# A change to a kernel

A Trainium2 kernel in raw Bass. Each change is traced through the code before it is run; then its result is given, and at the end why.

## The inputs

From the reference program:

~~~python
D_MODEL = 1024
BATCH = 1
SEQ = 1024
DEPTH = 1
DEC_BATCH = 1
DEC_SEQ = 1024
PAST_LEN = 128
GRID_W = 64
D_ATTN = D_MODEL // 2
HEAD_DIM = 64
N_Q_HEADS = D_ATTN // HEAD_DIM
N_KV_HEADS = 2
Q_PER_KV = N_Q_HEADS // N_KV_HEADS
KV_WIDTH = N_KV_HEADS * HEAD_DIM
Q_BLOCK = 128
ROPE_THETA = 10000.0
ROPE_SECTION = HEAD_DIM // 2
QK_EPS = 1e-6
D_LRU = D_MODEL - D_ATTN
N_LRU_HEADS = 8
LRU_HEAD_DIM = D_LRU // N_LRU_HEADS
CONV_WIDTH = 4
CONV_LEFT = CONV_WIDTH // 2
LRU_C = 8.0
D_MIX = D_ATTN + D_LRU
D_IN_PROJ = D_ATTN + 2 * KV_WIDTH + 2 * D_LRU
N_GROUPS = 4
EXPERTS_PER_GROUP = 4
N_EXPERTS = N_GROUPS * EXPERTS_PER_GROUP
TOP_K = 2
D_EXPERT = 256
LN_EPS = 1e-5
DEEPNORM_ALPHA = (2.0 * DEPTH) ** 0.25
DEEPNORM_BETA = (8.0 * DEPTH) ** -0.25
kernel_name = 'hymba_rglru_axial_gqa_hmoe_encoder'
~~~

The reference program's inputs, by name, type and shape:

~~~text
x_prompt: float32 [1, 1024, 1024]
x_sample: float32 [1, 1024, 1024]
ln_in_g: float32 [1024]
ln_in_b: float32 [1024]
w_in: float32 [1, 1024, 1792]
conv_w: float32 [1, 4, 512]
conv_b: float32 [1, 512]
lru_wa: float32 [1, 2, 8, 64, 64]
lru_ba: float32 [1, 2, 8, 64]
lru_wx: float32 [1, 2, 8, 64, 64]
lru_bx: float32 [1, 2, 8, 64]
lru_lambda: float32 [1, 2, 512]
q_norm_g: float32 [1, 64]
k_norm_g: float32 [1, 64]
attn_out_g: float32 [1, 512]
lru_out_g: float32 [1, 512]
w_out: float32 [1, 1024, 1024]
ln1_g: float32 [1, 1024]
ln1_b: float32 [1, 1024]
router_wg: float32 [1, 1024, 4]
router_bg: float32 [1, 4]
router_we: float32 [1, 1024, 4, 4]
router_be: float32 [1, 4, 4]
exp_w1: float32 [1, 16, 1024, 256]
exp_w3: float32 [1, 16, 1024, 256]
exp_w2: float32 [1, 16, 256, 1024]
ln2_g: float32 [1, 1024]
ln2_b: float32 [1, 1024]
~~~

## The kernel

This version passes the check below. Parts that the changes do not touch are left out, as marked.

~~~python
import math
from contextlib import ExitStack, contextmanager
import concourse.bass as bass
from concourse import mybir
F32 = mybir.dt.float32
BF16 = mybir.dt.bfloat16
F32R = mybir.dt.float32r
I32 = mybir.dt.int32
U32 = mybir.dt.uint32
ALU = mybir.AluOpType
ACT = mybir.ActivationFunctionType
AX = mybir.AxisListType.X
P = 128
D = 1024
KD = D // P
SEQS = 2
SEQ = 1024
T = SEQS * SEQ
NT = T // P
TPS = SEQ // P
CH = 256
# ... lines 22 to 24 left out
NQ = 8
# ... lines 26 to 32 left out
FT = LW // P
# ... lines 34 to 81 left out
def build(nc, x, ln_in_g, ln_in_b, w_in, conv_w, conv_b, lru_wa, lru_ba, lru_wx, lru_bx, lru_lambda,
# ... lines 83 to 87 left out
    q_dram = nc.dram_tensor("q_dram", (NT, P, NQ * P), F32, kind="Internal").ap()
# ... lines 89 to 93 left out
    with ExitStack() as whole:
# ... lines 95 to 98 left out
        with ExitStack() as kept:
# ... lines 100 to 105 left out
            lru_sums = sb("lru_sums", [P, SEQS * FT, TPS])
# ... lines 107 to 170 left out
def project_xy(nc, x, ln_g, ln_b, w_in, ident, identr, xc_dram, y_dram, k_hi, k_lo, v_all, wq_raw, wq_hi, raw, wq_lo,
               spare, h_dram, ht_hi_dram, ht_lo_dram, lru_vectors, lru_rows, quarter_decay, nhalf_decay,
               router, r_w, w_r, ln_rows):
    with ExitStack() as ctx:
        sb = lambda n, s, d=F32: ctx.enter_context(nc.sbuf_tensor(n, s, d))
        ps = lambda n, s, d=F32: ctx.enter_context(nc.psum_tensor(n, s, d))
# ... lines 177 to 192 left out
        ht = [v_all[:, j * TPS:(j + 1) * TPS, :].rearrange("p t n -> p (t n)") for j in range(2)]
# ... lines 194 to 245 left out
        def _(sp):
# ... lines 247 to 257 left out
            for t in range(2, NT):
# ... lines 259 to 262 left out
                if t == TPS:
                    sp.dma_start(wq_raw[:, 0:KD - K_LATE, 0:QKVW], wq_rows[:, 0:KD - K_LATE]).then_inc(wq_in[0], 16)
                if t == TPS + 2:
# ... lines 266 to 317 left out
        def _(act):
            def split(b):
                cols = slice(b * BW, (b + 1) * BW)
                act.wait_ge(w_in_sem[b], 16)
                act.activation(w_hi[:, :, cols], raw[:, :, cols], ACT.Copy).then_inc(hi_made, 1)
# ... lines 323 to 327 left out
            def turn(c):
                u = c % 2
                for j in range(2):
# ... lines 331 to 335 left out
                    act.activation(t_hi[u][:, j], tps[j][:], ACT.Copy).then_inc(hi_done, 1)
# ... lines 337 to 346 left out
            def evict(c, f):
                n = NF * c + f
                if f < FT:
# ... lines 350 to 352 left out
                    act.activation(xw[:, f, HALO:HALO + CH], acc[f % ACCS][:, 0:CH], ACT.Copy).then_inc(acc_free, 1)
# ... lines 354 to 375 left out
            def store_conv(c):
                a, b = span(c)
                first = c * CH - 1
                act.wait_ge(conv_done, FT * (c + 1))
                act.dma_start(xc_dram[:, :, first + a:first + b].rearrange("f p t -> p f t"), xo[c % 2][:, :, a:b])\
                   .then_inc(xc_stored[c % 2], 16)
            split(0)
            turn(0)
            for b in range(1, NB):
                split(b)
# ... lines 386 to 389 left out
            for c in range(NC):
                for f in range(NF):
# ... lines 392 to 406 left out
                    if c == NC - 1 and f < FT:
                        for k in (2 * f, 2 * f + 1):
# ... lines 409 to 412 left out
                            act.activation(wq_hi[:, k, 0:QKVW], wq_raw[:, k, 0:QKVW], ACT.Copy).then_inc(wq_made, 1)
                        if f == FT - 1:
                            act.wait_ge(router_made, 2)
                            act.activation(wq_hi[:, :, QKVW:], r_w[:, :, 0, :], ACT.Copy).then_inc(wq_made, 1)
# ... lines 417 to 426 left out
        def _(dve):
# ... lines 428 to 430 left out
            def split(f):
                cols = slice(f * P, (f + 1) * P)
                dve.wait_ge(hi_made, f * NB // NF + 1)
                dve.tensor_tensor(w_lo[:, :, cols], raw[:, :, cols], w_hi[:, :, cols].bitcast(F32), ALU.subtract)\
                   .then_inc(lo_made, 1)
# ... lines 436 to 468 left out
            def conv(c, f):
# ... lines 470 to 472 left out
                for n, w in enumerate((0, 1, 3)):
# ... lines 474 to 513 left out
            split(0)
            turn(0, 1)
            split(1)
            split(2)
            split(3)
            norms(1)
            split(4)
            split(5)
            gain(1)
            split(6)
            split(7)
# ... lines 525 to 550 left out
def load_router(nc, sp, router_wg, router_we, ln1_g, ln1_b, r_w, ln1_cols, loaded):
    with nc.allow_non_contiguous_dma("router columns and small per-feature vectors"):
        sp.dma_start(r_w[:, :, 0, 0:G], router_wg[0].rearrange("(k p) g -> p k g", p=P)).then_inc(loaded, 16)
        sp.dma_start(r_w[:, :, 0, G:RW], router_we[0].rearrange("(k p) g e -> p k (g e)", p=P)).then_inc(loaded, 16)
        for n, src in enumerate((ln1_g, ln1_b)):
            sp.dma_start(ln1_cols[:, n, :], src[0].rearrange("(k p) -> p k", p=P)).then_inc(loaded, 16)
def load_lru_rows(nc, sp, lru_ba, lru_bx, lru_lambda, lam, gb, loaded):
    with nc.allow_non_contiguous_dma("small per-feature vectors"):
        sp.dma_start(lam[:], lru_lambda[0].rearrange("d (f p) -> p d f", p=P)).then_inc(loaded, 16)
        for n, src in enumerate((lru_ba, lru_bx)):
# ... lines 561 to 563 left out
def qkv_lru(nc, raw, w_hi, w_lo, spare, q_g, k_g, rope, ident, identr, ht_hi_dram, ht_lo_dram, k_hi, k_lo, v_all, q_dram,
            lru_wa, lru_wx, xc_dram, y_dram, lru_dram, gb, quarter_decay, nhalf_decay, lru_sums, w_out, r_w, w_r, h_dram,
            small_rooms):
    with ExitStack() as ctx:
        sb = lambda n, s, d=F32: ctx.enter_context(nc.sbuf_tensor(n, s, d))
        ps = lambda n, s, d=F32: ctx.enter_context(nc.psum_tensor(n, s, d))
        sem = ctx.enter_context(semaphores(nc, "b_"))
        SUMS = 800
        UNITS = [(s, f) for s in range(SEQS) for f in range(FT)]
        NU = len(UNITS)
        TILES = [NT - 1, NT - 2] + list(range(NT - 2))
        turned_last = lambda t: [v[:, 1, :].rearrange("p (j k n) -> p j k n", j=2, k=KD)[:, t % 2] for v in (k_hi, k_lo)]
        GROUPS = [[0]] + [[2 * g - 1, 2 * g] for g in range(1, NU)] + [[NT - 1]]
        NG = 4
        GH = 2 * NG
        hr, k_st, g_b, (ss, ms, tmp, rs), wo_late = small_rooms
        gtab = sb("rope_gain", [P, 2, TPS, 2, HD])
# ... lines 581 to 586 left out
        def room(n):
            nonlocal taken
            taken += n
            return flat[:, taken - n:taken]
        sq = [room(QKW) for u in range(2)]
        rb = [room(QKW) for u in range(2)]
        xr = [room(QKW) for u in range(2)]
        both_rt = room(2 * QKW)
        rt = [both_rt[:, u * QKW:(u + 1) * QKW] for u in range(2)]
# ... lines 596 to 601 stand in the diff
        ys = sb("lru_y", [P, SEQ])
        xc = [sb(f"xc{j}", [P, SEQ]) for j in range(2)]
        r = [sb(f"lru_r{j}", [P, 2, SEQ]) for j in range(2)]
        i = spare[:, 0:2 * SEQ].rearrange("p (d t) -> p d t", d=2)
        th = sb("lru_th", [P, 2, SEQ])
        pj = [ps(f"pj{u}", [P, 1024]) for u in range(2)]
        tr = [ps(f"tr{j}", [P, 4, P], F32R) for j in range(2)]
        gp = [ps(f"gp{j}", [P, 512]) for j in range(2)]
# ... lines 610 to 616 stand in the diff
        scaled = sem("q_gain_scaled")
        rows_in = sem("qk_rows_loaded")
        tab_in = sem("rope_loaded")
        c_in = [sem(f"tile_loaded{u}") for u in range(2)]
        tables = sem("rope_tables_made")
        dve_link = sem("dve_link_b")
        pj_done = sem("pj_done")
        sq_done = sem("sq_done")
        ss_done = sem("ss_done")
        v_done = sem("v_done")
# ... lines 627 to 634 left out
        tr_free = sem("qk_transposed_read")
        q_stored = sem("q_stored")
# ... lines 637 to 640 left out
        gates_done = sem("gates_done")
# ... lines 642 to 653 left out
        last_sums = sem("last_sums_done")
        wo_in = [sem(f"w_out_loaded{n}") for n in range(len(WO_LOADS))]
# ... lines 656 to 664 left out
        def _(sp):
            def load_c(t):
                u = t % 2
                if t >= 4:
                    sp.wait_ge(pj_done, t - 1)
                for dst, src in ((c_hi, ht_hi_dram), (c_lo, ht_lo_dram)):
                    sp.dma_start(dst[u][:].rearrange("p k t -> p (k t)").bitcast(F32), src[TILES[t]]).then_inc(c_in[u], 16)
# ... lines 672 to 674 left out
            def load_x(n):
                if n >= 2:
                    sp.wait_ge(gates_done, GH * (n - 1))
                    sp.wait_ge(ix_done, n - 1)
                sp.dma_start(xc[n % 2][:], unit(xc_dram, n)).then_inc(x_in[n % 2], 16)
            def load_y(n):
                if n:
                    sp.wait_ge(lru_stored, 16 * n)
                    sp.wait_ge(squared, n)
                sp.dma_start(ys[:], unit(y_dram, n)).then_inc(y_in, 16)
            def store(n):
                sp.wait_ge(out_done, n + 1)
                sp.dma_start(unit(lru_dram, n), ys[:]).then_inc(lru_stored, 16)
# ... lines 688 to 692 left out
            for n, src in enumerate((lru_wa, lru_wx)):
                for d in range(2):
                    for c in range(2):
                        part = src[0, d].rearrange("(f c) i j -> c i f j", c=2)[c]
                        sp.dma_start(gw[c * LHD:(c + 1) * LHD, :, 2 * d + n, c * LHD:(c + 1) * LHD], part)\
                          .then_inc(gw_in, 16)
            load_x(1)
            load_c(2)
            load_y(0)
            for g in range(1, len(GROUPS)):
                if 2 * g + 1 < NT:
                    load_c(2 * g + 1)
                if g + 1 < NU:
# ... lines 706 to 719 stand in the diff
                        sp.dma_start(h_dram.rearrange("(t p) n -> p t n", p=P)[:, :, D:], hr[:]).then_inc(hr_stored, 16)
                store(g - 1)
                if g < NU:
                    load_y(g)
            sp.wait_ge(lru_stored, 16 * NU)
# ... lines 725 to 735 stand in the diff
                u = t % 2
                c = (c_hi[u], c_lo[u]) if t >= 2 else turned_last(TILES[t])
                if t >= 2:
                    pe.wait_ge(c_in[u], 32 * (t // 2))
                    pe.wait_ge(v_done, t - 1)
                for a, b in ((0, QW), (QW, NQW)):
# ... lines 742 to 750 stand in the diff
            def turn_w(n):
                pair, i = n // 4, n % 4
                for load, (a, b) in enumerate(WO_LOADS):
                    if i == 0 and 2 * pair <= a < 2 * pair + 2:
                        pe.wait_ge(wo_in[load], 16)
                if n < 2:
                    pe.wait_ge(sig_done, GH * NU)
                else:
                    pe.wait_ge(wo_read, n - 1)
                for j in range(4):
                    at = (2 * i + j // 2) * P
                    last = pe.transpose(gp[n % 2][:, j * P:(j + 1) * P], wo[2 * pair + j % 2][:, at:at + P], ident[:])
                last.then_inc(wo_turned, 1)
            def times_w(n):
                pair, i = n // 4, n % 4
                pe.wait_ge(wo_read, n + 1)
                if n == 0:
                    pe.wait_ge(v_done, NT - 1)
                for j in range(2):
                    last = pe.matmul(pj[0][0:RW, 2 * P * pair:2 * P * (pair + 1)], r_w[:, 2 * i + j, 0, :],
                                     wo_t[n % 2][:, 2 * P * j:2 * P * (j + 1)], start=i + j == 0, stop=i == 3 and j == 1)
                last.then_inc(wo_times, 1)
            def turn_r(half):
                pe.wait_ge(wr_read, half + 1)
                if half == 0:
                    pe.wait_ge(v_done, NT)
                for j in range(4):
                    k = 4 * half + j
                    last = pe.transpose(pj[1][:, k * RW:(k + 1) * RW], th[0:RW, half, j * P:(j + 1) * P], ident[0:RW, 0:RW])
                last.then_inc(wr_turned, 1)
            def back(t, uses):
                u = t % 2
                pe.wait_ge(lo_done, t + 1)
                for use in (3 * t + part for part in uses):
                    if use >= 2:
                        pe.wait_ge(tr_free, use - 1)
                    for j in range(4):
                        if use < 3 * t + 2:
                            src = q_st[u][:, 4 * (use - 3 * t) + j]
                        else:
                            src = k_st[u][:, j // NKV, j % NKV]
                        last = pe.transpose(tr[use % 2][:, j, :], src.rearrange("p c d -> p (c d)"), identr[:])
                    last.then_inc(tr_done, 1)
            def gates(n, pair):
                s, f = UNITS[n]
                pe.wait_ge(x_in[n % 2], 16 * (n // 2) + 16)
                if n == 0:
                    pe.wait_ge(gw_in, 128)
                for b in (2 * pair, 2 * pair + 1):
                    if GH * n + b >= 2:
                        pe.wait_ge(sig_done, GH * n + b - 1)
                    pe.matmul(gp[b % 2][:], gw[:, f, 2 * (b // 2 % 2) + b // 4, :], xc[n % 2][:, b % 2 * 512:(b % 2 + 1) * 512],
                              start=True, stop=True).then_inc(gates_done, 1)
# ... lines 804 to 841 stand in the diff
            def keep_sums(n, u):
                return act.activation(lru_sums[:, n, :], pj[u][:, SUMS:SUMS + TPS], ACT.Copy)
            def squares_of_output(n):
                act.wait_ge(out_done, n + 1)
                act.activation(r[n % 2][:, 1], ys[:], ACT.Square).then_inc(squared, 1)
            def square(t, unit=None):
                u = t % 2
                act.wait_ge(pj_done, t + 1)
                if t >= 2:
                    act.wait_ge(ss_done, t - 1)
                act.activation(sq[u], pj[u][:, 0:QKW], ACT.Square).then_inc(sq_done, 1)
                if t >= 2:
                    act.wait_ge(a_done, t - 1)
                    act.wait_ge(b_done, t - 1)
                act.activation(xr[u], pj[u][:, 0:QKW], ACT.Copy).then_inc(copied, 1)
                if unit is not None:
                    keep_sums(unit, u)
                act.activation(hr[:, TILES[t], :], pj[u][:, QKVW:NQW], ACT.Copy).then_inc(hr_done, 1)
                act.activation(v_all[:, TILES[t], :], pj[u][:, QKW:QKVW], ACT.Copy).then_inc(v_done, 1)
            def split(t):
                u = t % 2
                act.wait_ge(rt_done, t + 1)
                if t >= 2:
                    act.wait_ge(tr_done, 3 * (t - 1))
                rows = by_head(rt[u])
                act.activation(q_st[u][:, :, 0, :], rows[:, 0:NQ, :], ACT.Copy)
# ... lines 868 to 882 stand in the diff
                act.activation(k_hi[:, :, cols], tr[use % 2][:, 0:NKV, :].bitcast(F32), ACT.Copy)
                act.activation(k_lo[:, :, cols], tr[use % 2][:, NKV:, :].bitcast(F32), ACT.Copy)\
                   .then_inc(tr_free, 1)
            def read_w(n):
                act.wait_ge(wo_turned, n + 1)
                if n >= 2:
                    act.wait_ge(wo_times, n - 1)
                act.activation(wo_t[n % 2][:, 0:512], gp[n % 2][:], ACT.Copy).then_inc(wo_read, 1)
            def read_r(half):
                act.wait_ge(wo_times, UNITS_W // 2 * (half + 1))
                if half == 0:
                    act.wait_ge(product_done, NU)
                act.activation(th[0:RW, half, 0:512], pj[0][0:RW, half * 512:(half + 1) * 512], ACT.Copy).then_inc(wr_read, 1)
            def tanh_table():
                act.wait_ge(ones_made, 1)
                act.activation(warm[:], ones[:, 0:1], ACT.Tanh)
            def gate_tanhs(n, pair):
                s, f = UNITS[n]
                of_input, d = pair // 2, pair % 2
                dst = i if of_input else r[n % 2]
                if of_input and n:
                    act.wait_ge(scans_done, n)
                if not of_input and n >= 2:
                    act.wait_ge(out_done, n - 1)
                for b in (2 * pair, 2 * pair + 1):
                    act.wait_ge(gates_done, GH * n + b + 1)
                    act.activation(dst[:, d, b % 2 * 512:(b % 2 + 1) * 512], gp[b % 2][:], ACT.Tanh,
                                   bias=gb[:, 2 * d + of_input, f:f + 1], scale=0.5).then_inc(sig_done, 1)
            def decays(n):
                s, f = UNITS[n]
                a = r[n % 2]
                act.wait_ge(sig_done, GH * n + 4)
                if n:
                    act.wait_ge(product_done, n)
                for d in range(2):
                    quarter = quarter_decay[:, d, f:f + 1]
                    act.activation(th[:, d], a[:, d], ACT.Tanh, bias=quarter, scale=quarter).then_inc(th_done, 1)
                act.wait_ge(th_done, 2 * n + 2)
                for d in range(2):
                    nhalf = nhalf_decay[:, d, f:f + 1]
# ... lines 923 to 977 stand in the diff
            act.wait_ge(q_stored, 16 * NT)
        @block.vector
        def _(dve):
            link = Chain(dve, dve_link)
            def gated_x(n):
                dve.wait_ge(sig_done, GH * n + GH)
                dve.wait_ge(x_in[n % 2], 16 * (n // 2) + 16)
                dve.scalar_tensor_tensor(i, i, 1.0, xc[n % 2][:].unsqueeze(1).broadcast_to([P, 2, SEQ]),
                                         ALU.add, ALU.mult).then_inc(ix_done, 1)
# ... lines 987 to 1009 left out
            def roots(group):
                dve.wait_ge(ss_done, group[-1] + 1)
                if group[0]:
                    dve.wait_ge(xr_done, group[0])
                part = slice(0, 2) if len(group) > 1 else slice(group[0] % 2, group[0] % 2 + 1)
                link(dve.tensor_scalar(ms[:, part], ss[:, part], 1.0 / HD, QK_EPS, ALU.mult, ALU.add))
                rsqrt(dve, link, ms[:, part], rs[:, part], tmp[:, part])
# ... lines 1017 to 1021 left out
            def rotate(t):
                u, at = t % 2, TILES[t] % TPS
# ... lines 1024 to 1035 left out
            dve.memset(ones[:], 1.0).then_inc(ones_made, 1)
            for g, group in enumerate(GROUPS):
                turned = GROUPS[g - 1] if g else []
# ... lines 1039 to 1043 left out
                if 0 < g < NU:
                    scans(g - 1)
                for t in group:
                    squares(t)
                roots(group)
                for t in group:
                    normed(t)
                if 0 < g < NU:
                    output(g - 1)
                rotate(group[0])
            scans(NU - 1)
            output(NU - 1)
        @block.gpsimd
        def _(pool):
            pool.memset(gw[:], 0.0).then_inc(gw_zero, 1)
# ... lines 1059 to 1063 left out
            for kind in range(2):
                gain = g_b[:, kind:kind + 1, :]
                pool.tensor_tensor(gtab[:, kind, :, 0, :], tab[:, :, 0, :], gain.broadcast_to([P, TPS, HD]), ALU.mult)\
                    .then_inc(tables, 1)
                for f in range(2):
                    swapped = parts(gain)[:, :, :, 1 - f, :].broadcast_to([P, TPS, 2, HD // 4])
# ... lines 1070 to 1072 left out
            def swap(t):
                u, at = t % 2, TILES[t] % TPS
# ... lines 1075 to 1086 left out
            def split(t):
                u = t % 2
                rows = by_head(rt[u])
                pool.wait_ge(hi_done, t + 1)
                pool.tensor_tensor(q_st[u][:, :, 1, :], rows[:, 0:NQ, :], q_st[u][:, :, 0, :].bitcast(F32), ALU.subtract)
                pool.tensor_tensor(k_st[u][:, 1], rows[:, NQ:NH, :].unsqueeze(2).broadcast_to([P, NKV, 2, HD]),
                                   k_st[u][:, 0].bitcast(F32), ALU.subtract).then_inc(lo_done, 1)
            for g, group in enumerate(GROUPS):
                for t in GROUPS[g - 1] if g else []:
                    split(t)
                for t in group:
                    swap(t)
            split(NT - 1)
# ... lines 1100 to 1102 left out
def attend(nc, w_out, attn_g, lru_g, ln_g, ln_b, router_bg, router_be, r_w, w_r, ident,
           k_hi, k_lo, v_all, lru_dram, lru_sums, h_dram, q_dram, h1_dram, sum_dram, logits):
    with ExitStack() as ctx:
        sb = lambda n, s, d=F32: ctx.enter_context(nc.sbuf_tensor("d_" + n, s, d))
        ps = lambda n, s, d=F32: ctx.enter_context(nc.psum_tensor("d_" + n, s, d))
        sem = ctx.enter_context(semaphores(nc, "d_"))
        GQ = NQ // NKV
        HALF = TPS // 2
        PAIRS = NQ // 2
# ... lines 1112 to 1121 left out
        ones = sb("ones", [P, P])
        vs = sb("v_split", [P, NT, NKV, 2, HD], F32R)
        q_t = [sb(f"q_tile{u}", [P, NQ, P], F32R) for u in range(2)]
        pr = [sb(f"probs{j}", [P, SEQ]) for j in range(2)]
        pt_hi = sb("probs_t_hi", [P, TPS, 2, P], F32R)
        pt_lo = sb("probs_t_lo", [P, TPS, 2, P], F32R)
# ... lines 1128 to 1206 left out
        def run_heads(eng, first, head, aux):
# ... lines 1208 to 1211 left out
            first()
            tile(0, 0, 0, post=False, late=False)
            tile(1, 1, 0, late=False)
            for s in range(SEQS):
                with eng.Fori(max(1, s * TPS // 2), min((s + 1) * TPS // 2, NT // 2 - 1)) as n:
# ... lines 1217 to 1221 left out
        def _(sp):
            def load_q(t, u):
                sp.dma_start(q_t[u][:].rearrange("p h t -> p (h t)").bitcast(F32),
                             q_dram[bass.ds(t, 1)].rearrange("o p n -> (o p) n")).then_inc(q_in[u], 16)
            def load_h(t):
                sp.dma_start(hb[:], h_dram[bass.ds(t * P, P), :]).then_inc(h_in, 16)
            def load_y(t):
                sp.dma_start(yt[:], lru_dram[:, :, bass.ds(t * P, P)].rearrange("f p t -> p f t")).then_inc(y_in, 16)
            def store_h1(t):
                sp.wait_ge(h1_done, 2 * t + 2)
                for dst in (h1_dram, sum_dram):
                    sp.dma_start(dst[bass.ds(t * P, P), 0:D], h1[:]).then_inc(h1_stored, 16)
# ... lines 1234 to 1236 left out
            with nc.allow_non_contiguous_dma("small per-feature vectors and router columns"):
                sp.dma_start(out_g[:, 0:FT], attn_g[0].rearrange("(f p) -> p f", p=P)).then_inc(out_g_in, 16)
                sp.dma_start(out_g[:, FT:KD], lru_g[0].rearrange("(f p) -> p f", p=P)).then_inc(out_g_in, 16)
                for k in range(2):
                    sp.dma_start(raw[k], w_out[0, k * P:(k + 1) * P, :]).then_inc(raw_in[k], 16)
                load_y(0)
# ... lines 1243 to 1247 left out
            for k in range(2, KD):
                sp.wait_ge(lo_made, k - 1)
                sp.dma_start(raw[k % 2], w_out[0, k * P:(k + 1) * P, :]).then_inc(raw_in[k % 2], 16)
            sp.wait_ge(yl_done, 1)
            load_y(1)
            def during(t, u, late=True, is_last=False):
# ... lines 1254 to 1260 left out
                if not is_last:
                    sp.wait_ge(yl_done, t + 1)
                    load_y(t + 1)
# ... lines 1264 to 1270 left out
            for dst in (h1_dram, sum_dram):
                sp.dma_start(dst[T:T + P, 0:D], h1[:]).then_inc(h1_stored, 16)
            sp.wait_ge(last_h1, 2)
            for dst in (h1_dram, sum_dram):
                sp.dma_start(dst[T - P:T, 0:D], s_t[1][:, 0:D]).then_inc(h1_stored, 16)
            sp.wait_ge(h1_stored, 32 * NT + 64)
        @block.tensor
        def _(pe):
            pe.wait_ge(ones_made, 2)
            def scores(t, u, h):
                if h == 0:
                    pe.wait_ge(q_in[u], 8 * (t - u) + 16)
                for c in range(2):
                    out = s_ps[h % 2][:, c * 512:(c + 1) * 512]
                    keys = bass.ds((t // TPS) * SEQ + c * 512, 512)
                    pe.matmul(out, q_t[u][:, h, :], k_hi[:, h // GQ, keys], start=True, stop=False)
                    last = pe.matmul(out, q_t[u][:, h, :], k_lo[:, h // GQ, keys], start=False, stop=True)
                last.then_inc(s_done, 1)
            def head(t, u, s, h, nxt, post, beside):
# ... lines 1290 to 1300 left out
                if h % 2:
# ... lines 1302 to 1304 left out
                    for k in range(TPS):
                        if k % HALF == 0:
                            pe.wait_ge(ptl_done[k // HALF], n + 1)
                        for part in (pt_hi, pt_lo):
                            last = pe.matmul(ot_ps[:, 0:2 * P], vs[:, s * TPS + k, h // GQ].rearrange("p c d -> p (c d)"),
                                             part[:, k].rearrange("p e t -> p (e t)"),
                                             start=k == 0 and part is pt_hi, stop=k == TPS - 1 and part is pt_lo)
# ... lines 1312 to 1331 left out
            def sum_router():
                for k in range(KD):
                    last = pe.matmul(m_ps[:, 0:2 * RW], ones[:], r_w[:, k].rearrange("p c r -> p (c r)"),
                                     start=k == 0, stop=k == KD - 1)
                last.then_inc(rows_done, 1)
            def aux(t, u, h, post, late):
# ... lines 1338 to 1361 left out
                if h in (3, 5, 6):
                    project(0, (3, 5, 6).index(h))
# ... lines 1364 to 1377 left out
        def _(act):
            act.sem_inc(xn_done, 1)
            act.activation(vs[:, :, :, 0], v_all[:].rearrange("p t (g d) -> p t g d", g=NKV), ACT.Copy).then_inc(vh_made, 1)
# ... lines 1381 to 1386 left out
            def read_o(t, i):
                act.wait_ge(ot_done, PAIRS * t + i + 1)
                need(act, back_done, PAIRS * t + i)
                act.activation(ot[:], ot_ps[:, 0:2 * P], ACT.Copy).then_inc(ots_done, 1)
            def head(t, u, s, h, nxt, post, beside):
# ... lines 1392 to 1397 left out
                for c in range(2):
                    act.wait_ge(tr_done[c], n + 1)
                    act.activation(pt_hi[:, c * HALF:(c + 1) * HALF, h % 2], pt_ps[c][:], ACT.Copy).then_inc(pth_done[c], 1)
                if nxt[0]:
                    exp(*nxt[0])
                if not post:
                    act.wait_ge(raw_in[h % 2], 16 * (h // 2 + 1))
                    act.wait_ge(out_g_in, 32)
                    act.activation(w_hi[:, h, 0:D], raw[h % 2], ACT.Copy, scale=out_g[:, h:h + 1]).then_inc(hi_made, 1)
                    if h == 1:
                        act.wait_ge(wg_made, 1)
                        act.activation(w_hi[:, :, D:], w_rg[:], ACT.Copy).then_inc(rh_made, 1)
# ... lines 1410 to 1419 left out
            def aux(t, u, h, post, late):
# ... lines 1421 to 1430 left out
                if h == 7:
                    act.wait_ge(y_in, 16 * t + 16)
                    act.wait_ge(m_done, NQ * t + 5)
                    act.activation(m_hi[:, FT:KD], yt[:], ACT.Copy).then_inc(yh_done, 1)
# ... lines 1435 to 1437 left out
            act.activation(m_hi[:, 0:FT], m_ps[:].rearrange("p (k t) -> p k t", k=FT), ACT.Copy).then_inc(mh_done, 1)
# ... lines 1439 to 1442 left out
        def _(dve):
            dve.memset(ones[:], 1.0).then_inc(ones_made, 1)
# ... lines 1445 to 1461 left out
            def first():
# ... lines 1463 to 1470 left out
            def head(t, u, s, h, nxt, post, beside):
                n = NQ * t + h
                for c in range(2):
                    part = slice(c * HALF, (c + 1) * HALF)
# ... lines 1475 to 1552 left out
            def aux(t, u, h, post, late):
                use = NQ * t + h + 1
# ... lines 1555 to 1559 left out
                if h in (0, 2, 4) and post:
                    dve.wait_ge(m_done, use)
# ... lines 1562 to 1571 left out
                if h in (3, 5, 6) and post:
                    cut = (3, 5, 6).index(h)
                    dve.wait_ge(m_done, use)
                    add_attn(u, cut, m_ps).then_inc(m_free, 1)
                    if cut == 1:
                        dve.wait_ge(m_free, use)
# ... lines 1578 to 1581 left out
                if h == 7 and post:
                    dve.wait_ge(m_free, use - 1)
# ... lines 1584 to 1629 left out
        def _(pool):
            def affine(t, u):
                pool.wait_ge(xn_done, t + 2)
                pool.wait_ge(h1_stored, 32 * t + 32)
                for half in range(2):
                    part = slice(half * 512, (half + 1) * 512)
                    pool.tensor_tensor(h1[:, part], s_t[u][:, part], g_b[:, part], ALU.mult).then_inc(hg_done, 1)
                    pool.wait_ge(hg_done, 2 * t + half + 3)
                    pool.tensor_tensor(h1[:, part], h1[:, part], b_b[:, part], ALU.add).then_inc(h1_done, 1)
# ... lines 1639 to 1644 left out
def load_expert(sp, exp_w1, exp_w3, exp_w2, up_raw, down_raw, e, b, loaded):
    part = lambda w: w[0][bass.ds(e, 1)].rearrange("o (k p) n -> p (o k) n", p=P)
    sp.dma_start(up_raw[:, b, :, 0:DE], part(exp_w1)).then_inc(loaded, 16)
    sp.dma_start(up_raw[:, b, :, DE:2 * DE], part(exp_w3)).then_inc(loaded, 16)
    sp.dma_start(down_raw[:, b], part(exp_w2)).then_inc(loaded, 16)
def route(nc, logits, lists, tile_expert, split_at, pair_live, last_tile, h1_dram,
          exp_w1, exp_w3, exp_w2, up_w, down_w):
    with ExitStack() as ctx:
# ... lines 1653 to 1677 left out
        ones = sb("ones", [P, P], BF16)
# ... lines 1679 to 1708 left out
        PAIRS = 2 * NT
# ... lines 1710 to 1714 left out
        part = sb("part", [P, 2, PAIRS], BF16)
# ... lines 1716 to 1735 left out
        gates_done = sem("gates_done")
# ... lines 1737 to 1745 left out
        def _(pool):
# ... lines 1747 to 1749 left out
            pool.memset(ones[:], 1.0).then_inc(made, 1)
# ... lines 1751 to 1777 left out
        def _(act):
# ... lines 1779 to 1781 left out
            act.activation(lanes[:], lane_f[:].unsqueeze(2).broadcast_to([P, P, PAIRS]), ACT.Copy).then_inc(spread, 1)
            act.wait_ge(gap_done, 1)
            act.activation(x2[:], gap[:], ACT.Exp).then_inc(x2_done, 1)
            act.activation(tiles[:], tile_f[:].unsqueeze(2).broadcast_to([P, MT, PAIRS]), ACT.Copy).then_inc(spread, 1)
            act.wait_ge(gates_done, 1)
# ... lines 1787 to 1789 left out
            for w in (up_w, down_w):
                act.activation(w[1][:, 0], w[0][:, 0], ACT.Copy).then_inc(hi_made, 1)
# ... lines 1792 to 1794 left out
        def _(dve):
# ... lines 1796 to 1834 left out
            dve.tensor_tensor(gate[0][:, 0:NT, :], gate[0][:, 0:NT, :], gate[1][:, 0:NT, :], ALU.add).then_inc(gates_done, 1)
# ... lines 1836 to 1890 left out
        def _(pe):
# ... lines 1892 to 1895 left out
            pe.matmul(tot_ps[:].rearrange("p (e t) -> p e t", e=NE), ones[:], m, start=True, stop=True).then_inc(counted, 1)
# ... lines 1897 to 1903 left out
def experts(nc, exp_w1, exp_w3, exp_w2, up_w, down_w, ident, lists, tile_expert, split_at, pair_live, last_tile,
            h1_dram, sum_dram, first_rows, rows_in):
    with ExitStack() as ctx:
        sb = lambda n, s, d=F32: ctx.enter_context(nc.sbuf_tensor("e_" + n, s, d))
        ps = lambda n, s, d=F32: ctx.enter_context(nc.psum_tensor("e_" + n, s, d))
        sem = ctx.enter_context(semaphores(nc, "e_"))
        HALF = KD // 2
        UP_PARTS = 4
# ... lines 1912 to 1969 left out
        def make_up_lo(eng, e, i, made):
            rows = slice(i * (KD // UP_PARTS), (i + 1) * (KD // UP_PARTS))
# ... lines 1972 to 2109 left out
        def _(act):
# ... lines 2111 to 2115 left out
            def split_up(e, parts):
                for i in parts:
                    rows = slice(i * (KD // UP_PARTS), (i + 1) * (KD // UP_PARTS))
                    act.wait_ge(go, 1)
                    act.activation(buffer(up_hi, e, rows), buffer(up_raw, e, rows), ACT.Copy).then_inc(up_hi_made, 1)
# ... lines 2121 to 2135 left out
            def turn(j, u):
                for c in range(2):
                    act.wait_ge(t_done[c], j + 1)
                    act.activation(xt_hi[u][:, c * HALF:(c + 1) * HALF], t_ps[c][:], ACT.Copy).then_inc(xh_done[c], 1)
# ... lines 2140 to 2145 left out
            def turn_hid(j, u):
                act.wait_ge(h_done, j + 1)
                act.activation(ht_hi[:], h_ps[:], ACT.Copy).then_inc(hh_done, 1)
            run_tiles(act, begin, skip, split_first, up, turn, down, turn_hid, split_rest)
        @block.vector
        def _(dve):
# ... lines 2152 to 2156 left out
            def index(j, u):
                dve.nop(nofuse=True)
                dve.tensor_copy(ix[u][:], lists[:, bass.ds(j, 1)]).then_inc(ix_done, 1)
# ... lines 2160 to 2174 left out
            def turn(j, u):
                for c in range(2):
                    part = slice(c * HALF, (c + 1) * HALF)
# ... lines 2178 to 2197 left out
def combine(nc, ln_g, ln_b, sum_dram, out, first_rows, x_in):
    with ExitStack() as ctx:
# ... lines 2200 to 2202 left out
        GT = max(SIZES)
        FIRSTS = [sum(SIZES[:g]) for g in range(len(SIZES))]
        NG = len(SIZES)
# ... lines 2206 to 2211 left out
        rows = [sb(n, [1, D]) for n in ("g_row", "b_row")]
        ones = sb("ones", [1, P])
# ... lines 2214 to 2219 left out
        root = [sb(f"root{j}", [P, GT]) for j in range(2)]
# ... lines 2221 to 2251 left out
        def _(sp):
            for t in range(EARLY, NT):
                sp.dma_start(x[t], sum_dram[t * P:(t + 1) * P, :]).then_inc(x_in[t], 16)
            for t in STORES:
                if t in DVE_ALL:
                    sp.wait_ge(own_done, DVE_ALL.index(t) + 1)
                else:
                    sp.wait_ge(o_done, ON_ACT.index(t) + 1)
# ... lines 2260 to 2262 left out
        def _(pe):
            pe.wait_ge(consts, 2)
            pe.wait_ge(rows_in, 32)
            for n in range(2):
                for half in range(2):
                    cols = slice(512 * half, 512 * half + 512)
                    pe.matmul(wide[n][:, cols], ones[:], rows[n][:, cols], start=True, stop=True).then_inc(spread, 1)
        @block.vector
        def _(dve):
# ... lines 2272 to 2305 left out
            def gain(g):
                for t in range(FIRSTS[g], FIRSTS[g] + SIZES[g]):
                    if t in SHARED:
                        dve.wait_ge(spread, 2)
                        dve.wait_ge(xn_done, ON_ACT.index(t) + 1)
# ... lines 2311 to 2322 left out
            dve.memset(ones[:], 1.0).then_inc(consts, 1)
# ... lines 2324 to 2336 left out
        def _(act):
            act.dma_start(rows[0][:], ln_g.rearrange("(o n) -> o n", o=1)).then_inc(rows_in, 16)
            act.dma_start(rows[1][:], ln_b.rearrange("(o n) -> o n", o=1)).then_inc(rows_in, 16)
            def take_root(g):
# ... lines 2341 to 2349 left out
                act.activation(root[j][:, 0:n], mv[j][:, 0:n, 1], ACT.Sqrt, bias=eps[:]).then_inc(root_done, 1)
            def sums(t):
                g = ACT_SUMS[0] if t < FIRSTS[ACT_SUMS[1]] else ACT_SUMS[1]
                n, i = t - FIRSTS[ACT_SUMS[0]], t - FIRSTS[g]
                act.wait_ge(x_in[t], 16)
                if n:
                    act.wait_ge(sums_done, n)
                act.activation(junk[:], x[t], ACT.Copy, accum_out=total[g][:, i:i + 1]).then_inc(total_done, 1)
                act.wait_ge(total_done, n + 1)
                act.activation(less_mean[g][:, i:i + 1], total[g][:, i:i + 1], ACT.Copy, scale=-1.0 / D).then_inc(mean_done, 1)
                act.wait_ge(mean_done, n + 1)
                act.activation(junk[:], x[t], ACT.Square, bias=less_mean[g][:, i:i + 1],
                               accum_out=spread_sum[g][:, i:i + 1]).then_inc(sums_done, 1)
# ... lines 2363 to 2374 left out
            for n, kept in enumerate((g_b, b_b)):
                for half in range(2):
                    cols = slice(512 * half, 512 * half + 512)
                    act.wait_ge(spread, 2 * n + half + 1)
                    act.activation(kept[:, cols], wide[n][:, cols], ACT.Copy).then_inc(kept_done, 1)
# ... lines 2380 to 2395 left out
        def _(pool):
            for t in ON_ACT:
                if t in POOL_GAIN:
                    pool.wait_ge(kept_done, 2)
                    pool.wait_ge(xn_done, ON_ACT.index(t) + 1)
                    pool.tensor_tensor(x[t], x[t], g_b[:], ALU.mult).then_inc(pool_gain, 1)
                    pool.wait_ge(pool_gain, POOL_GAIN.index(t) + 1)
                    pool.wait_ge(kept_done, 4)
                else:
                    pool.wait_ge(xg_done, SHARED.index(t) + 1)
# ... lines 2406 to 2411 left out
    grid_w, theta, half = 64, 10000.0, HD // 4
# ... lines 2413 to 2437 left out
~~~

## The check

Each version is built for the chip and then run in the instruction-level simulator with its race detector on. The run must end, and the outputs must be finite and agree with the reference within bounds. A version can fail by a data race, a semaphore race, a deadlock, NaN or inf, wrong values, a read of memory that it has not written, or a refusal by the build. The simulator fills memory that was never written with NaN and refuses most reads of bytes that still belong to an earlier tile.

## Change 1, to the kernel above

~~~diff
--- before.py
+++ after.py
@@ -596,6 +596,7 @@
         tab = both_rt[:, 0:TPS * 2 * HD].rearrange("p (t c d) -> p t c d", t=TPS, c=2)
         q_t = room(NQ * P).bitcast(F32R).rearrange("p (h t) -> p h t", h=NQ)
         q_st = [sb(f"q_st{u}", [P, NQ, 2, HD], F32R) for u in range(2)]
+        q_rows = lambda t: q_t if t < NT - 1 else q_st[NT % 2][:].rearrange("p h c d -> p h (c d)")
         gw = sb("gate_w", [P, FT, NG, P])
         ones = sb("ones_b", [P, 2])
         warm = sb("tanh_warm", [P, 1])
@@ -610,7 +611,8 @@
         hr_done = sem("h_router_done")
         hr_stored = sem("h_router_stored")
         wo_early = [c_room[:, n * D:(n + 1) * D] for n in range(4)]
-        wo = wo_early[0::2] + [wo_late[:, k * D:(k + 1) * D] for k in range(KD - 2)]
+        wo_gates = gw[:].rearrange("p f g n -> p (f g n)")
+        wo = wo_early[0::2] + [wo_gates[:, k * D:(k + 1) * D] for k in range(2)] + [wo_late[:, k * D:(k + 1) * D] for k in range(KD - 4)]
         wo_t = wo_early[1::2]
         WO_LOADS = ((0, 1), (1, 2), (2, 4), (4, 6), (6, KD))
         UNITS_W = 2 * KD
@@ -706,14 +708,26 @@
                     load_x(g + 1)
                 if 2 * g + 2 < NT:
                     load_c(2 * g + 2)
-                if g >= NU - 1:
-                    rows = w_out[0].rearrange("(k p) n -> p k n", p=P)
+                rows = w_out[0].rearrange("(k p) n -> p k n", p=P)
+                if g == NU - 1:
                     for n, (a, b) in enumerate(WO_LOADS):
-                        if (b <= 2) != (g == NU - 1):
+                        if b <= 2:
+                            sp.wait_ge(pj_done, NT - 1)
+                            dst = wo[a]
+                        elif b <= 4:
+                            sp.wait_ge(gates_done, GH * NU)
+                            dst = wo_gates[:, (a - 2) * D:(b - 2) * D]
+                        else:
                             continue
-                        sp.wait_ge(pj_done, NT - 1 if b <= 2 else NT)
-                        dst = wo[a] if b <= 2 else wo_late[:, (a - 2) * D:(b - 2) * D]
                         sp.dma_start(dst.rearrange("p (k n) -> p k n", n=D), rows[:, a:b, :]).then_inc(wo_in[n], 16)
+                    store(NU - 2)
+                    sp.wait_ge(pj_done, NT)
+                    for n, (a, b) in enumerate(WO_LOADS):
+                        if a >= 4:
+                            sp.dma_start(wo_late[:, (a - 4) * D:(b - 4) * D].rearrange("p (k n) -> p k n", n=D), rows[:, a:b, :])\
+                              .then_inc(wo_in[n], 16)
+                    load_y(NU - 1)
+                    continue
                 if g == NU:
                     sp.wait_ge(hr_done, NT)
                     with nc.allow_non_contiguous_dma("the router's columns of h's rows"):
@@ -725,11 +739,11 @@
             sp.wait_ge(hr_stored, 16)
         @block.tensor
         def _(pe):
-            def sums(n, out):
+            def sums(n, out, first=SUMS):
                 pe.wait_ge(ones_made, 1)
                 pe.wait_ge(squared, n + 1)
                 for c in range(TPS):
-                    last = pe.matmul(out[:, SUMS + c:SUMS + c + 1], r[n % 2][:, 1, c * P:(c + 1) * P], ones[:, 0:1],
+                    last = pe.matmul(out[:, first + c:first + c + 1], r[n % 2][:, 1, c * P:(c + 1) * P], ones[:, 0:1],
                                      start=True, stop=True)
                 return last
             def front(t, unit=None):
@@ -742,9 +756,6 @@
                     for k in range(KD):
                         last = three_pass(pe, pj[u][:, a:b], (c[0][:, k, :], c[1][:, k, :]),
                                           (w_hi[:, k, a:b], w_lo[:, k, a:b]), k == 0, k == KD - 1)
-                if t == NT - 1:
-                    turn_w(0)
-                    turn_w(1)
                 if unit is not None:
                     last = sums(unit, pj[u])
                 last.then_inc(pj_done, 1)
@@ -804,38 +815,33 @@
             for g, group in enumerate(GROUPS):
                 turned = GROUPS[g - 1] if g else []
                 for t in group:
-                    front(t, g - 2 if g >= 2 and t == group[-1] else None)
+                    front(t, g - 2 if 2 <= g < NU and t == group[-1] else None)
                 if g == NU:
-                    for n in range(2):
-                        times_w(n)
-                        turn_w(n + 2)
+                    continue
                 for half in range(2):
                     if half < len(turned):
                         back(turned[half], (0, 1))
-                    if g < NU:
-                        gates(g, 2 * half)
+                    gates(g, 2 * half)
                     if half < len(turned):
                         back(turned[half], (2,))
-                    if g < NU:
-                        gates(g, 2 * half + 1)
-                    if g == NU and half == 0:
-                        times_w(2)
-                        times_w(3)
-            turn_w(4)
-            turn_w(5)
-            for n in range(4, 10):
-                times_w(n)
-                turn_w(n + 2)
-            back(NT - 1, (0, 1, 2))
-            turn_r(0)
-            for n in range(10, 12):
-                times_w(n)
-                turn_w(n + 2)
-            sums(NU - 1, pj[1]).then_inc(last_sums, 1)
-            for n in range(12, UNITS_W):
+                    gates(g, 2 * half + 1)
+            turn_w(0)
+            turn_w(1)
+            for n in range(UNITS_W):
                 times_w(n)
                 if n + 2 < UNITS_W:
                     turn_w(n + 2)
+                if n in (3, 6, 12):
+                    back(NT - 3 + (3, 6, 12).index(n), (0, 1))
+                if n in (4, 7, 13):
+                    back(NT - 3 + (4, 7, 13).index(n), (2,))
+                if n == 5:
+                    pe.wait_ge(v_done, NT)
+                    sums(NU - 2, pj[1]).then_inc(last_sums, 1)
+                if n == 9:
+                    turn_r(0)
+                if n == 14:
+                    sums(NU - 1, pj[1], SUMS + TPS).then_inc(last_sums, 1)
             turn_r(1)
         @block.scalar
         def _(act):
@@ -868,15 +874,15 @@
                 act.activation(k_st[u][:, 0], rows[:, NQ:NH, :].unsqueeze(2).broadcast_to([P, NKV, 2, HD]), ACT.Copy)\
                    .then_inc(hi_done, 1)
             def evict_q(t):
-                if t:
+                if 0 < t < NT - 1:
                     act.wait_ge(q_stored, 16 * t)
                 for part in range(2):
                     use = 3 * t + part
                     act.wait_ge(tr_done, use + 1)
-                    act.activation(q_t[:, 4 * part:4 * part + 4], tr[use % 2][:].bitcast(F32), ACT.Copy).then_inc(tr_free, 1)
+                    act.activation(q_rows(t)[:, 4 * part:4 * part + 4], tr[use % 2][:].bitcast(F32), ACT.Copy).then_inc(tr_free, 1)
             def evict_k(t):
                 act.wait_ge(tr_free, 3 * t + 2)
-                act.dma_start(q_dram[TILES[t]], q_t.rearrange("p h t -> p (h t)").bitcast(F32)).then_inc(q_stored, 16)
+                act.dma_start(q_dram[TILES[t]], q_rows(t).rearrange("p h t -> p (h t)").bitcast(F32)).then_inc(q_stored, 16)
                 use = 3 * t + 2
                 act.wait_ge(tr_done, use + 1)
                 cols = slice(TILES[t] * P, (TILES[t] + 1) * P)
@@ -923,55 +929,58 @@
                     act.activation(a[:, d], a[:, d], ACT.Exp, bias=nhalf, scale=nhalf).then_inc(da_done, 1)
             def root(n):
                 act.activation(th[:], th[:], ACT.Sqrt, scale=0.25).then_inc(root_done, 1)
-            for g, group in enumerate(GROUPS):
+            for g, group in enumerate(GROUPS[:NU]):
                 turned = GROUPS[g - 1] if g else []
-                if g in (1, NU):
+                if g == 1:
                     split(turned[0])
-                if g == NU:
-                    read_w(0)
-                    read_w(1)
-                square(group[0], g - 2 if g == NU else None)
-                if g < NU:
-                    tanh_table()
+                square(group[0])
+                tanh_table()
                 if len(turned) > 1:
                     split(turned[1])
-                if g == NU:
-                    read_w(2)
-                    read_w(3)
                 if len(group) > 1:
                     square(group[1], g - 2 if g >= 2 else None)
                 for half in range(2):
                     if half < len(turned):
                         evict_q(turned[half])
-                    if g < NU:
-                        gate_tanhs(g, 2 * half)
+                    gate_tanhs(g, 2 * half)
                     if half < len(turned):
                         evict_k(turned[half])
-                    if g < NU:
-                        gate_tanhs(g, 2 * half + 1)
-                if g < NU:
-                    decays(g)
+                    gate_tanhs(g, 2 * half + 1)
+                decays(g)
                 if 0 < g < NU - 1:
                     split(group[0])
-                if g < NU:
-                    root(g)
-                if 0 < g < NU:
+                root(g)
+                if 0 < g < NU - 1:
                     squares_of_output(g - 1)
+            read_w(0)
+            read_w(1)
+            split(NT - 3)
+            square(NT - 1)
+            read_w(2)
+            split(NT - 2)
+            read_w(3)
+            squares_of_output(NU - 2)
             read_w(4)
             read_w(5)
+            evict_q(NT - 3)
+            read_w(6)
+            evict_k(NT - 3)
+            read_w(7)
+            read_w(8)
+            evict_q(NT - 2)
+            read_w(9)
+            evict_k(NT - 2)
+            read_w(10)
+            read_r(0)
             split(NT - 1)
-            for n in range(6, 12):
+            for n in range(11, 15):
                 read_w(n)
-            read_r(0)
             evict_q(NT - 1)
+            read_w(15)
             evict_k(NT - 1)
-            read_w(12)
-            read_w(13)
             squares_of_output(NU - 1)
-            read_w(14)
-            read_w(15)
-            act.wait_ge(last_sums, 1)
-            keep_sums(NU - 1, 1)
+            act.wait_ge(last_sums, 2)
+            act.activation(lru_sums[:, NU - 2:NU, :], pj[1][:, SUMS:SUMS + 2 * TPS].rearrange("p (n c) -> p n c", c=TPS), ACT.Copy)
             read_r(1)
             act.wait_ge(wr_turned, 2)
             act.activation(w_r[:], pj[1][:, 0:KD * RW].rearrange("p (k r) -> p k r", k=KD), ACT.Copy)
~~~

### Trace

1. Hunks in order.
   - `q_rows(t)`: `q_t` for t<15, else `q_st[0]` viewed as [P,8,128].
   - `wo`: chunks 2,3 move into `gw`, 4..7 into the first four slots of `wo_late`.
   - SP: the trip g=7 loads all of `w_out`, with the store between its two parts, then loads y and continues.
   - PE: `sums` gains `first`; `turn_w(0/1)` leaves `front`; units 6 and 7 are summed into pj[1] columns 800..815; the tail is one loop over 16 units.
   - ACT: `evict_q/k` use `q_rows`; the group loop stops at g=7; the tail is a new straight list ending in a wait for `last_sums` 2.

2. Constants. FT=4, so NU=8 and GH=8. GROUPS[7]=[13,14], GROUPS[8]=[15]. `gw` is 4·4·128=2048 F32 columns, exactly 2·D, so `wo_gates` yields chunks 2 and 3 and `wo` has 2+2+4=8 entries. The load (2,4) is [P,2048] seen as k=2; (4,6) and (6,8) land at 0..2047 and 2048..4095 of `wo_late`, which formerly served six chunks. Shapes agree, and no tensor is added.

3. Is `gw` overwritten while the gates read it? SP waits `gates_done` at GH*NU=64. Each of the 8·8 gate matmuls increments it once, so 64 means the last one is complete. The memset and first loads precede the gates through `gw_in` 128. Its readers as `wo` are the transposes `turn_w(4..7)`; `turn_w(4)` has pair 1, i=0, and waits `wo_in[2]` for load (2,4). Closed by those two waits.

4. Are the early and late rooms free? Chunks 0,1 still wait `pj_done` 15 (tile 14 done, u=0). `wo_t`, in the other rooms, is written by `read_w` after `wo_turned`, and `turn_w(0)` is now issued after all of `front(15)`; the Trainium skill's TensorE page has matmuls completing in program order. `wo_late` still waits `pj_done` 16. It is now loaded before `load_y(7)`'s wait for `squared` 7; what it aliases is in left-out lines, but the buffer-specific wait is unchanged.

5. SP for deadlock. At g=7: `load_c(15)` needs `pj_done` 14. `gates_done` 64 needs ACT's `gate_tanhs(7)`, with `scans_done` 7 from DVE's g=7. `store(6)` needs `out_done` 7; y for unit 6 was loaded at SP g=6. `pj_done` 16 needs `front(15)`, whose `v_done` is 14. `load_y(7)` needs `squared` 7. At g=8 `hr_done` 16 comes from `square(15)`, then `store(7)`. None waits on a later SP instruction.

6. ACT's start of tail against PE. PE: `front(15)`, `turn_w(0)`, `turn_w(1)` (`sig_done` 64, `wo_in[0]`, `wo_in[1]`). ACT: `read_w(0)`, `read_w(1)`, `split(13)` (`tr_done` 36, already 39), `square(15)`. PE n=0: `times_w(0)` wants `wo_read` 1 and `v_done` 15, given by `square(14)`; `turn_w(2)` wants `wo_read` 1. ACT `read_w(2)` wants `wo_turned` 3, `wo_times` 1. `split(14)` wants `tr_done` 39. `read_w(3)` wants `wo_turned` 4, `wo_times` 2 from n=1. `squares_of_output(6)` wants `out_done` 7. `read_w(4)` and `read_w(5)` want `wo_turned` 5 and 6, `wo_times` 3 and 4, given at n=2 and n=3. All advance.

7. Middle trips. n=3 `back(13,(0,1))`: uses 39,40 want `tr_free` 38,39; evictions through tile 12 gave 39. `lo_done` 14 follows `split(13)`. ACT `evict_q(13)` takes `tr_done` 40,41 and makes `tr_free` 41. n=4: `turn_w(6)`, then use 41 wants `tr_free` 40. ACT `read_w(6)` needs `wo_turned` 7, `wo_times` 5; then `evict_k(13)` needs `tr_done` 42. n=6: `turn_w(8)` wants `wo_read` 7 and `wo_in[3]`, then uses 42,43 want 41,42. ACT `read_w(7)`, `read_w(8)` (`wo_turned` 9, `wo_times` 7) precede `evict_q(14)`, matching PE. n=7: `turn_w(9)`, use 44; ACT `read_w(9)`, `evict_k(14)`. The interleave is consistent.

8. `read_r(0)` after `read_w(10)` wants `wo_times` 8 and `product_done` 8. Could DVE's last product depend on a later ACT line? `square(15)`, `split(13)`, `split(14)` and `squares_of_output(6)` all stand earlier, and pool's `split(13)`, `split(14)` need only `hi_done` 14,15. Left-out DVE lines hide the exact increment, but both y for unit 7 and `root(7)` are obtainable by then. It reads bank 0 of pj[0] while n≥8 writes columns 512 and up, bank 1: no bank conflict. `turn_r(0)` at n=9 wants `wr_read` 1; `read_w(11)` needs only `times_w(9)` and `turn_w(11)`, issued before it.

9. Last trips. `split(15)` wants `tr_done` 42, present. n=12: `turn_w(14)`, uses 45,46 want `tr_free` 44,45, present after `evict_k(14)`. ACT `read_w(14)` wants `wo_turned` 15, `wo_times` 13; then `evict_q(15)`. n=13: `turn_w(15)`, use 47 wants 46; ACT `read_w(15)` then `evict_k(15)` at `tr_done` 48. n=14 `sums(7)` wants `squared` 8, issued after `evict_k(15)`; its `out_done` 8 needs y, loaded since `squared` 7. n=15 wants `wo_read` 16. `read_r(1)` wants `wo_times` 16, then `turn_r(1)`. It ends.

10. The sums in pj[1]. Units 0..5 ride on even tiles and are kept by `square(group[1], g - 2)`. Unit 6 is written at n=5 after `v_done` 16, so ACT's pj[1] reads are over. Columns 808..815 follow at n=14. Each matmul has `start=True`; the PSUM page says this clears bits over the bank, not data, and no later matmul accumulates onto 800..807. ACT's single read waits `last_sums` 2; the remaining PE work is pj[0] and later pj[1] bank 0. `lru_sums[:, 6:8]` matches (n c), c=8. `r[0][:,1]` is not overwritten after unit 6.

11. `q_st[0]` as tile 15's rows. Tile 15 itself uses `q_st[1]`. `evict_q(15)` first waits `tr_done` 46, behind `back(14)`'s last read, which itself followed `lo_done` 15 from pool. The skipped `q_stored` wait protected `q_t`, not written here. Two stores may be in flight on `q_stored`, but the last intermediate wait, 224 at t=14, precedes issue of store 14; the final wait is the full 256. View [P,4,128] equals `tr`'s shape.

12. Weighing. No cycle, unordered overlap or shape error appears. The riskiest access is the `w_out` load into `gw`, closed by `sp.wait_ge(gates_done, GH * NU)`; next is tile 15's eviction into `q_st[0]`, closed by the `tr_done` wait. Residual doubt lies in the left-out DVE waits and the alias of `wo_late`. Forecast: the version passes.

Verdict before the run: it passes the check (chance of passing: 87 in 100).

### Result

The version passed the check. It also gave the right result on a Trainium2 chip.

## Why change 1 passed

A near version deadlocked:

~~~text
DeadlockException: Deadlock detected!
simulate(): machine quiescent with 11 timeline(s) still parked — deadlock:
  Core 0: ACT waits for an instruction of its own.
  The program has branches, so an instruction said to be still to come may never run.
  Core 0: ACT is stuck at I-5224 (EventSemaphore, just before kernel.py:885): b_q_stored (Sem122) is 208 and must be >= 224. ACT I-5232 (DMACopy, kernel.py:888) would add 16, but comes 5 instructions after this wait, on the same engine; 1 more instruction would add to it.
[cut]
~~~

From that version to this one:

~~~diff
--- before.py
+++ after.py
@@ -832,16 +832,13 @@
                 if n + 2 < UNITS_W:
                     turn_w(n + 2)
-                if n == 4:
-                    back(NT - 2, (0, 1))
+                if n in (3, 6, 12):
+                    back(NT - 3 + (3, 6, 12).index(n), (0, 1))
+                if n in (4, 7, 13):
+                    back(NT - 3 + (4, 7, 13).index(n), (2,))
                 if n == 5:
-                    back(NT - 2, (2,))
                     pe.wait_ge(v_done, NT)
                     sums(NU - 2, pj[1]).then_inc(last_sums, 1)
-                if n == 8:
+                if n == 9:
                     turn_r(0)
-                if n == 11:
-                    back(NT - 1, (0, 1))
-                if n == 12:
-                    back(NT - 1, (2,))
                 if n == 14:
                     sums(NU - 1, pj[1], SUMS + TPS).then_inc(last_sums, 1)
@@ -958,4 +955,5 @@
             read_w(0)
             read_w(1)
+            split(NT - 3)
             square(NT - 1)
             read_w(2)
@@ -963,20 +961,23 @@
             read_w(3)
             squares_of_output(NU - 2)
-            for n in range(4, 7):
-                read_w(n)
+            read_w(4)
+            read_w(5)
+            evict_q(NT - 3)
+            read_w(6)
+            evict_k(NT - 3)
+            read_w(7)
+            read_w(8)
             evict_q(NT - 2)
-            read_w(7)
+            read_w(9)
             evict_k(NT - 2)
-            for n in range(8, 10):
-                read_w(n)
+            read_w(10)
             read_r(0)
             split(NT - 1)
-            for n in range(10, 14):
+            for n in range(11, 15):
                 read_w(n)
             evict_q(NT - 1)
-            read_w(14)
+            read_w(15)
             evict_k(NT - 1)
             squares_of_output(NU - 1)
-            read_w(15)
             act.wait_ge(last_sums, 2)
             act.activation(lru_sums[:, NU - 2:NU, :], pj[1][:, SUMS:SUMS + 2 * TPS].rearrange("p (n c) -> p n c", c=TPS), ACT.Copy)
~~~

The easiest place to break was tile `NT - 3` = 13. `GROUPS[:NU]` now ends at g=7, which only turns tiles 11 and 12, so tiles 13, 14 and 15 must all be turned in the straight tail. The new `split(NT - 3)`, `evict_q(NT - 3)` and `evict_k(NT - 3)`, with PE's `back(NT - 3 + ..., ...)` at n=3 and n=4, do this for tile 13.

The near version went straight to tile 14. Stores of tiles 0 to 12 give `q_stored` 13·16 = 208, while `evict_q(14)` waits for 16·14 = 224. That is the message's wait. The named I-5232 is likely the store in `evict_k(14)`, behind that wait on ACT; the one further adder is likely tile 15's. With tile 13's store issued first, 224 is reachable.

The other counters tell the same by hand count (not run singly): `back(14)` wants `tr_free` 41 and 42 where only 39 would stand, and `lo_done` 15 behind a missing `hi_done`.

The rule comes from the code and the message: a wait for `16 * t` on a tile index needs every earlier tile's increment, and where the waiting engine issues them itself, as ACT does for `q_stored`, they must be issued before it on that engine.

The trace in hindsight. The forecast was right. Step 7 decided it: tile 13's uses 39 to 41 are made and evicted before uses 42 to 44, and its counts hold on recount (`tr_free` 39, then 41, then 42). It did not count `q_stored`: `evict_q(13)` needs 208, which tiles 0 to 12 supply, and `evict_q(14)` needs 224, which needs tile 13's store. Step 11 names 224 without this sum. Step 8 rested on left-out DVE lines for `product_done`, and step 4 on the unseen alias of `wo_late`. The passing run settles the first as far as ending goes and found no race on the second; the chip run gave the right result.

To carry over. When a loop's last trip is replaced by a straight tail, list every tile that trip handled and check that each one's producer, eviction and store appear in order. Index-based waits such as `16 * t` count on none being skipped.
